# A change to a kernel

A Trainium2 kernel in raw Bass. Each change is traced through the code before it is run; then its result is given, and at the end why.

## The inputs

From the reference program:

~~~python
D_MODEL = 2048
BATCH = 1
SEQ = 256
DEPTH = 2
DEC_BATCH = 8
DEC_SEQ = 1
PAST_LEN = 2048
PAGE_SIZE = 128
HEAD_DIM = 128
N_MIX_HEADS = D_MODEL // HEAD_DIM
N_MEM_HEADS = 4
N_SELF_HEADS = N_MIX_HEADS - N_MEM_HEADS
KV_A = 2
G_A = N_SELF_HEADS // KV_A
KV_B = 4
G_B = N_SELF_HEADS // KV_B
IDX_HEADS = 16
IDX_DIM = 64
TOPK_MAX = 256
N_MEM = 256
N_GROUPS = 4
EXPERTS_PER_GROUP = 4
N_EXPERTS = N_GROUPS * EXPERTS_PER_GROUP
TOP_IN_GROUP = 2
D_EXPERT = D_MODEL // 4
Q_BLOCK = 128
N_A_LAYERS = (DEPTH + 1) // 2
N_B_LAYERS = DEPTH // 2
DN_ALPHA = (2 * DEPTH) ** 0.25
DN_BETA = (8 * DEPTH) ** -0.25
LN_EPS = 1e-5
NEG_INF = -1e30
FORGET_BIAS = 4.0
QS = N_SELF_HEADS * HEAD_DIM
QM = N_MEM_HEADS * HEAD_DIM
KA = KV_A * HEAD_DIM
KB = KV_B * HEAD_DIM
QI = IDX_HEADS * IDX_DIM
SPLIT_A = (QS, QS + KA, QS + 2 * KA, QS + 2 * KA + QI, QS + 2 * KA + QI + IDX_DIM,
           QS + 2 * KA + QI + IDX_DIM + IDX_HEADS)
COLS_A = SPLIT_A[-1] + QM
COLS_B = SPLIT_B[-1] + QM
~~~

The reference program's inputs, by name, type and shape:

~~~text
x_prompt: float32 [1, 256, 2048]
x_sample: float32 [8, 1, 2048]
mem_prompt: float32 [1, 256, 2048]
cache_a_k: float32 [1, 160, 128, 2, 128]
cache_a_v: float32 [1, 160, 128, 2, 128]
cache_a_ik: float32 [1, 160, 128, 64]
cache_b_k: float32 [1, 160, 128, 4, 128]
cache_b_v: float32 [1, 160, 128, 4, 128]
cache_b_lf: float32 [1, 160, 128, 12]
cache_mem_k: float32 [2, 8, 256, 4, 128]
cache_mem_v: float32 [2, 8, 256, 4, 128]
page_table: int32 [8, 16]
w_in_a: float32 [1, 2048, 3664]
w_in_b: float32 [1, 2048, 3084]
b_f: float32 [1, 12]
w_mem_kv: float32 [2, 2048, 1024]
w_o: float32 [2, 2048, 2048]
ln1_g: float32 [2, 2048]
ln1_b: float32 [2, 2048]
ln2_g: float32 [2, 2048]
ln2_b: float32 [2, 2048]
w_r1: float32 [2, 2048, 4]
b_r1: float32 [2, 4]
w_r2: float32 [2, 4, 2048, 4]
b_r2: float32 [2, 4, 4]
w_gate: float32 [2, 16, 2048, 512]
w_up: float32 [2, 16, 2048, 512]
w_down: float32 [2, 16, 512, 2048]
~~~

## The kernel

This version passes the check below. Parts that the changes do not touch are left out, as marked.

~~~python
import concourse.bass as bass
from concourse import mybir
from contextlib import ExitStack
import numpy as np
F32 = mybir.dt.float32
BF16 = mybir.dt.bfloat16
I32 = mybir.dt.int32
ALU = mybir.AluOpType
ACT = mybir.ActivationFunctionType
AX = mybir.AxisListType
P = 128
D = 2048
KC = D // P
SEQ = 256
NB = 8
T = SEQ + NB
PAGES = 16
# ... lines 18 to 20 left out
H = 12
HM = 4
IH = 16
# ... lines 24 to 29 left out
NE = 16
# ... lines 31 to 33 left out
MAX_EXTRA = 2 * T // (CAP + 1)
MAX_QUADS = QUADS + -(-MAX_EXTRA // 4)
# ... lines 36 to 41 stand in the diff
COLS_A, COLS_B = 3664, 3084
IK_EARLY = 6
# ... lines 44 to 46 left out
def const_table():
    parts, at = [], 0
    def add(name, a):
        nonlocal at
        full = np.zeros((P, a.shape[1]), np.float32)
        full[:a.shape[0]] = a
        CONST[name] = (at, a.shape[1])
        parts.append(full)
        at += a.shape[1]
# ... lines 56 to 59 left out
    add("before", (i[:, None] < i[None, :]).astype(np.float32))
    k = np.arange(SEQ)
# ... lines 62 to 69 stand in the diff
    for b in range(NB):
# ... lines 71 to 77 left out
    j = np.arange(2 * HM)
    add("fold4", np.concatenate([(i[:, None] // 64 == j[None] // HM) &
# ... lines 80 to 86 stand in the diff
    add("entry_expert", np.broadcast_to(np.where(np.arange(ENTRIES) < NE, np.arange(ENTRIES), 0), (P, ENTRIES)))
    add("entry", np.broadcast_to(np.arange(ENTRIES - NE), (P, ENTRIES - NE)))
# ... lines 89 to 109 left out
        before = self.used[s]
# ... lines 111 to 129 left out
def step_kernel(nc, i, o):
    with ExitStack() as ctx:
        sems = {}
        def S(name):
            if name not in sems:
                sems[name] = ctx.enter_context(nc.semaphore(name))
            return sems[name]
        def sb(name, cols, dt=F32, rows=P):
            return ctx.enter_context(nc.sbuf_tensor(name, [rows, cols], dt))
        ring = [sb(f"ring{k}", UNIT) for k in range(RING)]
        X = sb("X", KC * T)
# ... lines 141 to 145 left out
        wr = sb("wr", KC * 20)
        ARENA = 17160
        arena = sb("arena", ARENA)
        B = [ctx.enter_context(nc.psum_tensor(f"bank{k}", [P, 512], F32)) for k in range(8)]
        def cst(name, rows=P, lo=0):
            a, n = CONST[name]
            return consts[lo:lo + rows, a:a + n]
        ident = cst("ident")
        def ar(at, n, rows=P):
            return arena[0:rows, at:at + n]
        Xc = [X[:, c * T:(c + 1) * T] for c in range(KC)]
        Ac = [AT[:, c * T:(c + 1) * T] for c in range(KC)]
        Xv = X[:, :].rearrange("p (c t) -> p c t", t=T)
# ... lines 159 to 161 left out
        lay = []
        for layer in range(2):
# ... lines 164 to 177 left out
            if layer == 0:
# ... lines 179 to 185 stand in the diff
            if layer == 1:
                a.vT = a.S[:, 0:nk * T]
            work = place(5120)
            a.KTs = work[:, 0:1024]
            a.KN = a.KTs
            a.qiT = work[:, 1024:1024 + 8 * T]
            a.LF = work[:, 1024:1024 + PAGES * P]
# ... lines 193 to 199 stand in the diff
            a.PTn = work[0:NB, 2112:2112 + P]
            a.sc = [work[:, 2240 + 512 * k:2752 + 512 * k] for k in range(3)]
# ... lines 202 to 224 left out
            a.st = place(16)
# ... lines 226 to 255 stand in the diff
        M.LE = ar(at, ENTRIES); at += ENTRIES
        M.d3 = ar(at, 12); at += 12
        M.g3 = ar(at, 12); at += 12
        M.no = ar(at, 8); at += 8
# ... lines 260 to 266 left out
        for layer in range(2):
# ... lines 268 to 278 left out
        def arrived(eng, layer, name, k=0):
# ... lines 280 to 282 left out
        def leave(mm, layer, name, k=0):
            mm.then_inc(free(layer, units[layer][name, k][0]), 1)
        def left(eng, layer, name, k=0):
            s, _, v, _ = units[layer][name, k]
# ... lines 287 to 291 left out
        def load_pages(eng, regs, sem, b, first, n, cache, dst):
            w = min(n, 8)
            for g in range(first, first + n, w):
                eng.reg_load(regs[0:w], ptab[0:1, b * PAGES + g:b * PAGES + g + w])
                for k in range(w):
# ... lines 297 to 307 stand in the diff
            sp.dma_start(consts[:, :], i["consts"]).then_inc(S("consts_in"), 16)
# ... lines 309 to 421 left out
        def _(pool):
            for layer in range(2):
                a = lay[layer]
                if layer == 0:
                    pool.memset(a.QIz, 0.0).then_inc(S("zeroed"), 1)
                else:
                    pool.wait_ge(S("ln_out"), 2 * KC)
                    pool.memset(a.LF.rearrange("p (g r) -> p g r", r=32)[:, :, 0:8], 0.0).then_inc(S("zeroed"), 1)
# ... lines 430 to 439 stand in the diff
            def bump(name, k=1):
# ... lines 441 to 497 left out
            def indexer(a):
# ... lines 499 to 510 left out
                pe.transpose(B[6][0:NB, P:P + 64], a.KI[0:64, SEQ:T], ident[0:64, 0:64]).then_inc(S("kiwi_rows"), 1)
# ... lines 512 to 514 left out
                pe.wait_ge(S("wblock_copied"), 1)
# ... lines 516 to 521 stand in the diff
                        pe.wait_ge(S("ixp_relu"), n - 1)
                    for s in range(2):
                        mm = pe.matmul(B[4 + 2 * (n % 2) + s][:, 0:SEQ],
# ... lines 525 to 543 stand in the diff
                    if j:
# ... lines 545 to 573 stand in the diff
                rows(4)
                pe.wait_ge(S("ix_rows_copied"), 5)
            def forget_gates(a):
                u = arrived(pe, 1, "f")
                for c in range(KC):
                    pe.wait_ge(S("ln_out"), KC + c + 1)
# ... lines 580 to 625 left out
                def product(g):
                    q, j, kv = groups[g]
                    pe.wait_ge(S("ks_copied"), base + 4 * g + 4)
                    if layer == 0 and g < 8 and kv == 0:
                        pe.wait_ge(S("mask_added"), j + 1)
                    for s in range(4):
                        mm = pe.matmul(B[j][32 * s:32 * s + 32, :],
                                       a.Qz[:, (kv * NB + 4 * q + s) * 32:(kv * NB + 4 * q + s + 1) * 32],
                                       a.KTk[(4 * g + s) % 6], start=(q == 0 and kv == 0),
                                       stop=(q == 1 and kv == a.nk - 1))
                        if kv == a.nk - 1 and s < per_unit:
                            leave(mm, layer, "k", per_unit * (4 * q + j) + s)
                    return mm
# ... lines 639 to 688 left out
            def attention(layer, a):
# ... lines 690 to 787 left out
                for n in range(22):
# ... lines 789 to 805 left out
                    elif n >= 3 and n % 2:
# ... lines 807 to 821 stand in the diff
                    pe.wait_ge(S(f"scatter_added_l{layer}"), n_quad * 32 + (c + 1))
                    mm = pe.matmul(B[0][:, 0:T], cst("mean"), Xc[c], start=(c == 0), stop=(c == KC - 1))
                mm.then_inc(S("ln_mean"), 1)
# ... lines 825 to 832 left out
            def mix(layer):
                k_ln = 2 * layer
                for k in range(4):
                    bank0 = 4 * (k % 2)
                    for half in range(2):
                        u = arrived(pe, layer, "o", 2 * k + half)
                        if k >= 2 and half == 0:
                            pe.wait_ge(S("mixed"), 12 * layer + 4 * (k - 1))
                        if k == 1 and half == 0:
                            pe.wait_ge(S("sums_read"), layer + 1)
                        for f in range(4):
                            for c in range(8):
# ... lines 845 to 866 stand in the diff
                    mm = pe.transpose(B[6][:, j * 80:(j + 1) * 80], u[0:80, j:j + 4 * (P - 1) + 1:4], ident[0:80, 0:80])
                leave(mm, layer, "r")
            def last_rows():
                for t in range(3):
                    rows = P if t < 2 else NB
# ... lines 872 to 915 stand in the diff
                        if q >= 4:
# ... lines 917 to 926 stand in the diff
                        slots = [moe_unit(layer, 12 * a + first + 2 * half + s, it)[0:2] for s in range(2)]
                        for slot, v in slots:
                            pe.wait_ge(full(layer, slot), v)
# ... lines 930 to 1029 left out
        def _(act):
# ... lines 1031 to 1034 left out
            def copy(out, in_, scale=1.0):
                return act.activation(out, in_, ACT.Copy, scale=scale)
# ... lines 1037 to 1057 left out
            def indexer(a):
# ... lines 1059 to 1069 left out
                for k in range(2):
                    load_ik(range(0, 3) if k == 0 else range(3, IK_EARLY))
                    slab(0, "qi", k, heads(a.qiT[:, k * 4 * T:(k + 1) * 4 * T], 4), T)
# ... lines 1073 to 1081 stand in the diff
                        act.wait_ge(S("ixp_added"), n - 1)
# ... lines 1083 to 1085 left out
                    r.then_inc(S("ixp_relu"), 1)
                def relu(j):
                    w = 512 if j < 4 else 1
                    act.wait_ge(S("ix_scores"), j + 1)
                    if j:
                        act.wait_ge(S("ix_rows"), j)
                    act.activation(a.tb[:, 0:w], (B[2 + j % 2] if j < 4 else B[4])[:, 0:w], ACT.Relu,
                                   scale=64 ** -0.5).then_inc(S("ix_relu"), 1)
                def rows(j):
# ... lines 1095 to 1108 stand in the diff
                rows(4)
            def diagonal(tile, offset, p0, rows, dims):
                v = tile[p0:p0 + rows, offset:offset + 1]
                return bass.AP(tensor=v.tensor, offset=v.offset, ap=[list(v.ap[0])] + [[s, n] for s, n in dims])
            def forget_gates(a):
# ... lines 1114 to 1121 left out
                copy(a.lfn[:, 0:2 * H], B[5][:, 0:2 * H]).then_inc(S("lf_nat"), 1)
                copy(a.lfn[0:NB, 2 * H:3 * H], B[5][0:NB, 2 * H:3 * H]).then_inc(S("lf_nat"), 1)
                copy(a.cq, B[5][:, 3 * H:5 * H], -1.0).then_inc(S("lf_nat"), 1)
                act.wait_ge(S("lf_nat"), 3)
                store(o["b_lf_p"][0, 0].rearrange("(t p) d -> p t d", p=P),
# ... lines 1127 to 1133 stand in the diff
                    dims = [(1, a.G), (4 * 32 + H, 2), (32, 4)]
                    copy(diagonal(a.Qz, kv * NB * 32 + 8 + a.G * kv, 0, P, dims),
                         src.rearrange("p h (q s) -> p h q s", s=4)).then_inc(S("qz_built"), 1)
                src = a.qmT[:, :].rearrange("p (h t) -> p h t", t=T)[:, :, SEQ:T]
                copy(diagonal(a.Qmz, 0, 0, P, [(NB * 32 + 1, HM), (32 + 4, NB)]), src).then_inc(S("qz_built"), 1)
            def sample_scores(layer, a):
                nm, rs = a.st[:, 8:10], a.st[:, 10:12]
                base, n_self = layer * KT_STEPS, NB * a.nk * 4
# ... lines 1142 to 1206 left out
            def squares(k):
                load_table(ACT.Sqrt)
                for c in range(KC):
                    act.wait_ge(S("ln_centred"), 16 * k + c + 1)
                    if 16 * k + c >= 4:
                        act.wait_ge(S("ln_square_used"), 16 * k + c - 3)
                    act.activation(M.sq[c % 4], Xc[c], ACT.Square).then_inc(S("ln_square"), 1)
                act.wait_ge(S("ln_var"), k + 1)
                act.activation(M.rstd, M.rstd, ACT.Sqrt).then_inc(S("ln_std"), 1)
                load_table(ACT.Exp)
# ... lines 1217 to 1226 left out
            def token_rows():
                for t in range(3):
                    rows = P if t < 2 else NB
                    for q in range(4):
                        n = 4 * t + q + 1
# ... lines 1232 to 1261 stand in the diff
                        copy(M.xsT[:, 512 * q:512 * (q + 1)], B[2 + q % 4][:, :]).then_inc(sm("gather_copied"), 1)
                def exp_gate(it, a):
                    for k in (2, 3):
                        slot, _, v = moe_unit(layer, 12 * a + k, it)
                        act.wait_ge(free(layer, slot), v)
# ... lines 1267 to 1270 left out
                def rows_out(it, a):
                    for q in range(4):
                        if q < 3:
                            act.wait_ge(sm("down_ready"), it * 6 + (3 * a + q + 1))
                        else:
                            for s in range(2):
                                slot, _, v = moe_unit(layer, 12 * a + 10 + s, it)
# ... lines 1278 to 1369 left out
        def _(dve):
            chain = [0]
            def link(ins):
                chain[0] += 1
                ins.then_inc(S("dve_chain"), 1)
                dve.wait_ge(S("dve_chain"), chain[0])
# ... lines 1376 to 1502 left out
            def router_weights(layer):
                dve.wait_ge(S("bias_in"), 80)
                dve.wait_ge(S("lnp_copied"), 1)
# ... lines 1506 to 1512 stand in the diff
                dve.sem_inc(S("sums_read"), 1)
            def mix(layer):
                k_ln = 2 * layer
                for k in range(3):
                    left(dve, layer, "o", 2 * k + 1)
                    for f in range(4):
# ... lines 1519 to 1538 stand in the diff
                dve.tensor_scalar(M.rstd, M.rstd, EPS, None, ALU.add).then_inc(S("ln_var"), 1)
                shift(layer, 0)
                dve.wait_ge(S("ln_std"), k_ln + 1)
                link(dve.reciprocal(M.rstd, M.rstd))
# ... lines 1543 to 1557 stand in the diff
                    dve.tensor_tensor(Xc[c], Xc[c], B[0][:, 0:T], ALU.subtract).then_inc(S("ln_centred"), 1)
                dve.wait_ge(S("ln_square_used"), 16 * (k + 1))
                dve.tensor_scalar(M.rstd, B[1][:, 0:T], EPS, None, ALU.add).then_inc(S("ln_var"), 1)
                dve.wait_ge(S("ln_std"), k + 1)
                link(dve.reciprocal(M.rstd, M.rstd))
                for c in range(KC):
                    dve.tensor_tensor(Xc[c], Xc[c], M.rstd, ALU.mult).then_inc(S("ln_normed"), 1)
            def route(layer):
                v3 = lambda x, n: x.rearrange("p (t k) -> p t k", k=n)
# ... lines 1567 to 1624 stand in the diff
                link(dve.tensor_scalar(slot, slot, -1.0, None, ALU.add))
# ... lines 1626 to 1669 left out
                def link(ins, done):
                    lk.n += 1
                    ins.then_inc(sm("quad_chain"), 1)
                    dve.wait_ge(sm("quad_chain"), done * lk.per + (lk.base + lk.n))
                def pick(done):
                    link(dve.tensor_tensor(sel12, cst("slot").unsqueeze(1).broadcast_to((P, 12, CAP)),
                                           M.d3.unsqueeze(2).broadcast_to((P, 12, CAP)), ALU.is_equal), done)
# ... lines 1677 to 1740 left out
LINKS_PER_QUAD = 12
# ... lines 1742 to 1767 left out
~~~

## The check

Each version is built for the chip and then run in the instruction-level simulator with its race detector on. The run must end, and the outputs must be finite and agree with the reference within bounds. A version can fail by a data race, a semaphore race, a deadlock, NaN or inf, wrong values, a read of memory that it has not written, or a refusal by the build. The simulator fills memory that was never written with NaN and refuses most reads of bytes that still belong to an earlier tile.

## Change 1, to the kernel above

~~~diff
--- before.py
+++ after.py
@@ -36,6 +36,7 @@
 ENTRIES = 4 * (MAX_QUADS + 1)
 CHUNKS = -(-T // CAP) - 1
 RING, UNIT = 6, 4096
+N_ITEMS = 10
 ITEMS = [("self", t, hp, P * (t + 1)) for t in range(2) for hp in range(6)] + \
         [("mem", t, hp, SEQ) for t in range(2) for hp in range(2)]
 KT_STEPS = NB * 2 * 4 + 2 * NB
@@ -62,8 +63,9 @@
     add("causal", np.concatenate([np.where(k[None] <= (i + P * t)[:, None], 0.0, NEG) for t in range(2)], 1))
     add("dist", np.concatenate([(i + P * t)[:, None] - k[None] for t in range(2)], 1))
     add("slot", np.broadcast_to(np.arange(CAP), (P, CAP)))
-    rep16 = np.zeros((IH, P))
+    rep16 = np.zeros((P, P))
     rep16[np.arange(P) % IH, i] = 1
+    rep16[64:64 + NB] = i[:NB, None] < i[None, :] % 64
     add("rep16", rep16)
     add("own16", (i[:, None] // IH == np.arange(NB)[None]).astype(np.float32))
     rep12, own12 = np.zeros((H, P)), np.zeros((P, NB))
@@ -80,7 +82,7 @@
                                  (i[:, None] % 32 == HM * (2 * m + j[None] // HM) + j[None] % HM)
                                  for m in range(NB // 2)], 1))
     add("first", np.broadcast_to(np.tile([4.0, 3.0, 2.0, 1.0], 3), (P, 12)))
-    add("valid", np.stack([np.ones(P), np.ones(P), i < NB], 1))
+    add("valid", np.stack([np.ones(P), np.ones(P), i % 64 < NB], 1))
     e, c = np.divmod(np.arange(NE * CHUNKS), CHUNKS)
     add("chunk_base", np.broadcast_to(CAP * (c + 1.0), (P, NE * CHUNKS)))
     add("chunk_expert", np.broadcast_to(e.astype(np.float32), (P, NE * CHUNKS)))
@@ -179,7 +181,6 @@
                 a.vT = place(nk * T)
             a.VN = place(2 * a.W)
             a.VNs = place(a.W, NB)
-            a.memK_at = at
             a.memK = place(HM * SEQ)
             a.memV = place(2 * 512)
             a.S = place(L1 + 3)
@@ -193,7 +194,9 @@
             a.KTk = [work[:, 512 * k:512 * k + 512] for k in range(6)]
             a.Qz = work[:, 3072:3072 + nk * NB * 32]
             a.Qmz = work[:, 4096:4096 + HM * NB * 32]
-            a.QIz = a.Qmz
+            a.KTi = [work[:, x:x + 512] for x in (0, 512, 3136, 3648, 4160)]
+            a.QIz = work[:, 4672:4672 + P]
+            a.kin = work[:, 4800:4804]
             a.mvT = a.Qmz
             a.PT = work[:, 0:PAGES * P]
             a.PTm = work[:, 2048:2112]
@@ -226,30 +229,32 @@
             lay.append(a)
         M = Lay()
         at = 0
-        M.xtok = ar(at, 3 * D); at += 3 * D
-        M.lgT = ar(at, T, 20); at += T
-        M.lg = ar(at, 60); at += 60
-        M.a4 = [ar(at + 12 * k, 12) for k in range(8)]; at += 96
-        M.w16 = [ar(at + 48 * k, 48) for k in range(4)]; at += 192
-        M.c1 = [ar(at + 3 * k, 3) for k in range(12)]; at += 36
-        at = lay[1].memK_at
-        assert 3 * D + 648 <= at
+        M.xtok = ar(at, 3 * D)
+        parts = ar(at, 15 * D // 4).bitcast(BF16); at += 15 * D // 4
+        M.part = [[parts[:, (3 * t + k) * D:(3 * t + k + 1) * D] for k in range(3)] for t in range(2)]
+        M.part.append([parts[:, 6 * D + k * D // 2:6 * D + (k + 1) * D // 2] for k in range(3)])
         M.xsT = AT[:, 0:KC * 2 * P]
-        at += 2048
+        M.ys = ar(at, D)
+        M.rest = [ar(at + 512 * k, 512) for k in range(4)]; at += D
+        M.sel = ar(at, 3 * P).bitcast(BF16); at += 3 * P
+        M.sg = ar(at, 6 * P); at += 6 * P
         M.ex = ar(at, 512); at += 512
         M.hh = ar(at, 512); at += 512
-        M.hT = ar(at, 512); at += 1024
-        M.ys = ar(at, D); at += D
-        M.sel = ar(at, 6 * P); at += 6 * P
-        M.sg = ar(at, 6 * P); at += 6 * P
+        M.hT = ar(at, 512); at += 512
         M.sq = [ar(at + T * k, T) for k in range(4)]
         M.rstd = ar(at + 4 * T, T)
         M.ind = ar(at, (ENTRIES - NE) * NE * CHUNKS)
         assert (ENTRIES - NE) * NE * CHUNKS <= 3 * T
         M.gt = [ar(at + (3 + k) * T, T) for k in range(2)]; at += 5 * T
         M.sh = ar(at, T); at += T
-        M.wrg = ar(at, KC * 20); at += KC * 20
+        M.sqs = ar(at, T); at += T
+        M.wrg = ar(at, KC * 20 + 108); at += KC * 20 + 108
         M.lb = ar(at, 4, 20); at += 4
+        M.lgT = ar(at, T, 20); at += T
+        M.lg = ar(at, 60); at += 60
+        M.a4 = [ar(at + 12 * k, 12) for k in range(10)]; at += 120
+        M.w16 = [ar(at + 48 * k, 48) for k in range(4)]; at += 192
+        M.c1 = [ar(at + 3 * k, 3) for k in range(12)]; at += 36
         M.cnt = ar(at, 16); at += 16
         M.fl = [ar(at + 64 * k, 64) for k in range(4)]; at += 256
         M.LB = ar(at, ENTRIES); at += ENTRIES
@@ -297,11 +302,16 @@
                     page = eng.snap(regs[k], min_val=0, max_val=N_POOL - 1)
                     eng.dma_start(dst(g + k), cache[bass.ds(page, 1)].rearrange("a p w -> (a p) w")).then_inc(sem, 16)
         def row_item(n):
-            q, t = divmod(n, 3)
-            rows = P if t < 2 else NB
-            g, h = divmod(q, 2)
-            block = M.xtok[0:rows, t * D + 1024 * g:t * D + 1024 * (g + 1)].rearrange("r (j p) -> r j p", j=8)
-            return q, t, rows, block[:, :, 64 * h:64 * (h + 1)]
+            if n < 8:
+                q, t = divmod(n, 2)
+                g, h = divmod(q, 2)
+                cols = slice(1024 * g, 1024 * (g + 1))
+            else:
+                q, t, h, cols = 3, 2, n - 8, slice(0, 1024)
+            blocks = [M.part[t][k][:, cols].rearrange("r (j p) -> r j p", j=8) for k in range(3)]
+            return q, t, [x[:, :, 64 * h:64 * (h + 1)] for x in blocks]
+        def by8(x):
+            return x.rearrange("r (j p) -> r j p", j=8)
         block = ctx.enter_context(nc.Block())
         @block.sync
         def _(sp):
@@ -430,10 +440,20 @@
                 pool.wait_ge(S("memory_done"), layer + 1)
                 pool.memset(a.Qz, 0.0).then_inc(S("zeroed"), 1)
                 pool.memset(a.Qmz, 0.0).then_inc(S("zeroed"), 1)
-                pool.wait_ge(S("mixed"), 12 * (layer + 1))
-                pool.memset(M.lg, 0.0).then_inc(S("zeroed"), 1)
-        ZERO = [1, 3, 4, 7, 8]
-        ZERO_LF = 5
+                base = N_ITEMS * layer
+                for n in range(N_ITEMS + 1):
+                    if n < N_ITEMS:
+                        _, _, out = row_item(n)
+                        pool.wait_ge(S("high_made"), base + n + 1)
+                        rest = by8(M.rest[n % 4])
+                        pool.tensor_tensor(rest, rest, out[0], ALU.subtract).then_inc(S("rest_made"), 1)
+                    if n:
+                        _, _, out = row_item(n - 1)
+                        pool.wait_ge(S("mid_made"), base + n)
+                        pool.tensor_tensor(out[2], by8(M.rest[(n - 1) % 4]), out[1], ALU.subtract)\
+                            .then_inc(S("low_made"), 1)
+        ZERO = [1, 3, 6]
+        ZERO_LF = 4
         @block.tensor
         def _(pe):
             cnt = {}
@@ -516,6 +536,11 @@
                 for k in range(2):
                     slab(0, "qi", k, Xc, T)
                 slabs_done()
+                q = a.qiT.rearrange("p (c t) -> p c t", t=T)[:, :, SEQ:T]
+                for s in range(2):
+                    mm = pe.matmul(B[0][64 * s:64 * s + 64, 0:64], ident[:, 64 - 64 * s:128 - 64 * s], q,
+                                   start=True, stop=True)
+                mm.then_inc(S("qi_swapped"), 1)
                 for n in range(16):
                     t, c = divmod(n, 8)
                     if n >= 2:
@@ -525,19 +550,18 @@
                                        a.qiT[64 * s:64 * s + 64, c * T + t * P:c * T + (t + 1) * P],
                                        a.KI[64 * s:64 * s + 64, 0:SEQ], start=True, stop=True)
                     mm.then_inc(S("ixp_scores"), 1)
-                pe.wait_ge(S("qiz_built"), 2)
+                pe.wait_ge(S("qiz_built"), 6)
                 pe.wait_ge(S("ixp_relu"), 16)
                 pe.wait_ge(S("ik_in"), 16 * PAGES * IK_EARLY)
                 late = arrived(pe, 0, "ik")
-                def product(n):
-                    j, b = divmod(n, NB)
-                    pe.wait_ge(S("kt_copied"), n + 1)
-                    if b == 0 and j >= 2:
+                def product(j):
+                    pe.wait_ge(S("kt_copied"), 4 * j + 4)
+                    if j >= 2:
                         pe.wait_ge(S("ix_relu"), j - 1)
-                    mm = pe.matmul(B[2 + j % 2][:, :], a.QIz[:, b * P:(b + 1) * P],
-                                   a.KTs[:, 512 * (n % 2):512 * (n % 2) + 512], start=(b == 0), stop=(b == NB - 1))
-                    if b == NB - 1:
-                        mm.then_inc(S("ix_scores"), 1)
+                    for g in range(4):
+                        mm = pe.matmul(B[2 + j % 2][32 * g:32 * g + 32, :], a.QIz[:, 32 * g:32 * g + 32],
+                                       a.KTi[(4 * j + g) % 5], start=True, stop=True)
+                    mm.then_inc(S("ix_scores"), 1)
                 def rows(j):
                     w = 512 if j < 4 else 1
                     pe.wait_ge(S("ix_relu"), j + 1)
@@ -545,29 +569,28 @@
                         pe.wait_ge(S("ix_rows_copied"), j)
                     pe.matmul(B[5][0:NB, 0:w], a.Wb, a.tb[:, 0:w], start=True, stop=True)\
                       .then_inc(S("ix_rows"), 1)
-                for n in range(32):
-                    j, b = divmod(n, NB)
+                for n in range(16):
+                    j, g = divmod(n, 4)
                     bump("kt")
-                    if n >= 2:
-                        pe.wait_ge(S("kt_copied"), n - 1)
+                    if n >= 3:
+                        pe.wait_ge(S("kt_copied"), n - 2)
                     for pg in range(4):
-                        keys, at = (a.IK, b * PAGES * 64) if b < IK_EARLY else (late, (b - IK_EARLY) * PAGES * 64)
-                        at += (4 * j + pg) * 64
                         for s in range(2):
-                            mm = pe.matmul(B[n % 2][64 * s:64 * s + 64, pg * P:(pg + 1) * P],
+                            b = 2 * g + s
+                            keys, at = (a.IK, b * PAGES * 64) if b < IK_EARLY else (late, (b - IK_EARLY) * PAGES * 64)
+                            at += (4 * j + pg) * 64
+                            mm = pe.matmul(B[(0, 1, 6)[n % 3]][64 * s:64 * s + 64, pg * P:(pg + 1) * P],
                                            keys[:, at:at + 64], ident, start=True, stop=True)
                     mm.then_inc(S("kt_ready"), 1)
-                    if n:
-                        product(n - 1)
-                        if n % NB == 1 and n > NB:
-                            rows(j - 1)
-                product(31)
-                for b in range(NB):
-                    if b == 0:
-                        pe.wait_ge(S("ixp_relu"), 16)
-                    mm = pe.matmul(B[4][:, 0:1], a.QIz[:, b * P:(b + 1) * P], a.KI[:, SEQ + b:SEQ + b + 1],
-                                   start=(b == 0), stop=(b == NB - 1))
-                    if b == 0:
+                    if n % 4 == 0 and n:
+                        product(j - 1)
+                    if n % 4 == 2 and j:
+                        rows(j - 1)
+                product(3)
+                for g in range(4):
+                    mm = pe.matmul(B[4][32 * g:32 * g + 32, 0:1], a.QIz[:, 32 * g:32 * g + 32], a.kin[:, g:g + 1],
+                                   start=True, stop=True)
+                    if g == 0:
                         leave(mm, 0, "ik")
                 mm.then_inc(S("ix_scores"), 1)
                 rows(3)
@@ -807,15 +830,15 @@
                         fold((n - 3) // 2)
                 pe.wait_ge(S("p_out_copied"), base + len(ITEMS))
                 pe.wait_ge(S("at_done"), layer + 1)
-            def squares(k, cs, logits=False):
+            def squares(k, cs):
                 for c in cs:
                     pe.wait_ge(S("ln_square"), 16 * k + c + 1)
                     pe.matmul(B[1][:, 0:T], cst("mean"), M.sq[c % 4], start=(c == 0), stop=(c == KC - 1))\
                       .then_inc(S("ln_square_used"), 1)
-                    if logits:
-                        mm = pe.matmul(B[2][0:20, 0:T], M.wrg[:, 20 * c:20 * c + 20], Xc[c], start=(c == 0), stop=(c == KC - 1))
-                        if c == KC - 1:
-                            mm.then_inc(S("ln_sums"), 1)
+            def raw_logits(layer, cs):
+                for c in cs:
+                    mm = pe.matmul(B[2][:, 0:T], M.wrg[:, 20 * c:20 * c + P], Xc[c], start=(c == 0), stop=(c == KC - 1))
+                return mm
             def layer_norm(k, n_quad):
                 layer = k // 2
                 for c in range(KC):
@@ -845,22 +868,22 @@
                                 mm = pe.matmul(B[bank0 + f][:, 0:T], u[:, c * 512 + f * P:c * 512 + (f + 1) * P],
                                                Ac[8 * half + c], start=(half == 0 and c == 0),
                                                stop=(half == 1 and c == 7))
-                            if k == 3 and half == 1 and f < 3:
-                                if f == 0:
-                                    pe.wait_ge(S("wr_scaled"), layer + 1)
-                                squares(k_ln, range(4 * f, 4 * f + 4), True)
+                            if k == 3 and half == 1 and f == 2:
+                                pe.wait_ge(S("squares_summed"), layer + 1)
+                                pe.matmul(B[1][:, 0:T], cst("mean"), M.sqs, start=True, stop=False)
+                                pe.wait_ge(S("wr_scaled"), 2 * (layer + 1))
+                                raw_logits(layer, range(12))
                         leave(mm, layer, "o", 2 * k + half)
                         if k == 0 and half == 0:
                             router_sums(layer)
                         if k == 3 and half == 0:
-                            pe.wait_ge(S("mixed"), 12 * (layer + 1))
-                            for c in range(12):
-                                mm = pe.matmul(B[0][:, 0:T], cst("mean"), Xc[c], start=(c == 0), stop=(c == 11))
-                            mm.then_inc(S("ln_mean"), 1)
+                            pe.wait_ge(S("rows_summed"), layer + 1)
+                            pe.matmul(B[0][:, 0:T], cst("mean"), M.sh, start=True, stop=True).then_inc(S("ln_mean"), 1)
                 for c in range(12, KC):
                     pe.wait_ge(S("ln_centred"), 16 * k_ln + c + 1)
                     pe.matmul(B[3][:, 0:T], cst("mean"), Xc[c], start=(c == 12), stop=(c == KC - 1))
-                    squares(k_ln, [c], True)
+                    mm = raw_logits(layer, [c])
+                squares(k_ln, range(12, KC))
             def router_weights(layer):
                 u = arrived(pe, layer, "r")
                 for j in range(4):
@@ -872,44 +895,54 @@
                     for q in range(4):
                         n = 4 * t + q + 1
                         if n > 4:
-                            pe.wait_ge(S("token_rows_copied"), 24 + n - 4)
+                            pe.wait_ge(S("token_rows_copied"), n - 4)
                         if t == 0:
                             pe.wait_ge(S("ln_out"), 3 * KC + 4 * q + 4)
                         for c in range(4):
                             mm = pe.transpose(B[2 + n % 4][0:rows, c * P:(c + 1) * P],
                                               Xc[4 * q + c][:, t * P:t * P + rows], ident)
                         mm.then_inc(S("last_rows"), 1)
-            def token_rows(layer, q):
-                pe.wait_ge(S("ln_out"), KC * 2 * layer + 4 * q + 4)
-                for n in range(3 * q, 3 * q + 3):
-                    _, t, rows, _ = row_item(n)
+            def token_rows(layer, items):
+                base = N_ITEMS * layer
+                for n in items:
+                    q, t, _ = row_item(n)
+                    pe.wait_ge(S("ln_out"), KC * 2 * layer + 4 * q + 4)
                     if n >= 3:
-                        pe.wait_ge(S("token_rows_copied"), 12 * layer + n - 2)
+                        pe.wait_ge(S("high_made"), base + n - 2)
                     for c in range(4):
-                        mm = pe.transpose(B[4 + n % 3][0:rows, c * P:(c + 1) * P],
-                                          Xc[4 * q + c][:, t * P:t * P + rows], ident)
+                        if t < 2:
+                            mm = pe.transpose(B[4 + n % 3][:, c * P:(c + 1) * P],
+                                              Xc[4 * q + c][:, t * P:(t + 1) * P], ident)
+                        else:
+                            for g in range(2):
+                                mm = pe.matmul(B[4 + n % 3][64 * g:64 * g + NB, c * P:(c + 1) * P],
+                                               Xc[8 * g + 4 * (n - 8) + c][:, SEQ:T], ident, start=True, stop=True)
                     mm.then_inc(S("token_rows"), 1)
             def experts(layer):
                 sm = lambda name: S(f"{name}_l{layer}")
                 pe.wait_ge(S("logits_copied"), layer + 1)
-                for t in range(3):
-                    rows = P if t < 2 else NB
-                    mm = pe.transpose(B[7][0:rows, 64 + 20 * t:84 + 20 * t], M.lgT[:, t * P:t * P + rows], ident[0:20, 0:20])
+                for t in range(2):
+                    pe.transpose(B[7][:, 64 + 20 * t:84 + 20 * t], M.lgT[:, t * P:(t + 1) * P], ident[0:20, 0:20])
+                for g in range(2):
+                    mm = pe.matmul(B[7][64 * g:64 * g + NB, 104:124], M.lgT[:, SEQ:T], ident[0:20, 0:20],
+                                   start=True, stop=True)
                 mm.then_inc(S("logit_rows"), 1)
-                for q in range(3):
-                    token_rows(layer, q)
+                token_rows(layer, range(6))
                 pe.wait_ge(S("chosen"), layer + 1)
                 sel = M.w16[0]
                 for t in range(4):
                     out = B[7][:, 16 * t:16 * t + 16]
                     for g in range(min(t + 1, 3)):
-                        rows = P if g < 2 else NB
-                        m = cst("before") if g == t else cst("ones")
-                        mm = pe.matmul(out, m[0:rows, :], sel[0:rows, 16 * g:16 * g + 16],
-                                       start=(g == 0), stop=(g == min(t, 2)))
+                        rows = slice(0, P if g < 2 else NB)
+                        m = cst("ones")[rows, :]
+                        if g == t:
+                            m = cst("before")
+                            if t == 2:
+                                m, rows = cst("rep16", NB, 64), slice(64, 64 + NB)
+                        mm = pe.matmul(out, m, sel[rows, 16 * g:16 * g + 16], start=(g == 0), stop=(g == min(t, 2)))
                 mm.then_inc(S("ranks"), 1)
-                token_rows(layer, 3)
-                pe.wait_ge(S("token_rows_copied"), 12 * (layer + 1))
+                token_rows(layer, range(6, N_ITEMS))
+                pe.wait_ge(S("low_made"), N_ITEMS * (layer + 1))
                 def gather(done):
                     pe.wait_ge(sm("chosen_slots"), done + 1)
                     for q in range(8):
@@ -917,10 +950,14 @@
                             pe.wait_ge(sm("gather_copied"), done * 8 + (q - 3))
                         for c in range(2):
                             for t in range(3):
-                                rows = P if t < 2 else NB
-                                at = t * D + (2 * q + c) * P
-                                mm = pe.matmul(B[2 + q % 4][:, c * 2 * P:(c + 1) * 2 * P], M.xtok[0:rows, at:at + P],
-                                               M.sel[0:rows, t * 2 * P:(t + 1) * 2 * P], start=(t == 0), stop=(t == 2))
+                                at = (2 * q + c) * P
+                                rows = slice(0, P)
+                                if t == 2:
+                                    rows, at = slice(64 * (q // 4), 64 * (q // 4) + NB), at % 1024
+                                for k in range(3):
+                                    mm = pe.matmul(B[2 + q % 4][:, c * 2 * P:(c + 1) * 2 * P],
+                                                   M.part[t][k][rows, at:at + P], M.sel[rows, t * 2 * P:(t + 1) * 2 * P],
+                                                   start=(t == 0 and k == 0), stop=(t == 2 and k == 2))
                         mm.then_inc(sm("gathered"), 1)
                 def gate_up(it, a, first, bank):
                     for half in range(2):
@@ -1073,9 +1110,14 @@
                 act.wait_ge(S("zeroed"), ZERO[0])
                 act.wait_ge(S("slab_copied"), 2)
                 q = a.qiT[:, 0:8 * T].rearrange("p (c t) -> p c t", t=T)[:, :, SEQ:T]
+                act.wait_ge(S("qi_swapped"), 1)
+                swapped = B[0][:, 0:64].rearrange("p (c b) -> p c b", b=NB)
                 for s in range(2):
-                    dst = diagonal(a.QIz, s, 64 * s, 64, [(2, 8), (P + IH, NB)])
-                    copy(dst, q[64 * s:64 * s + 64]).then_inc(S("qiz_built"), 1)
+                    half = slice(64 * s, 64 * s + 64)
+                    for x, odd in ((q, s), (swapped, 1 - s)):
+                        copy(diagonal(a.QIz, 16 * s + odd, 64 * s, 64, [(2, 8), (32, 4)]), x[half, :, s::2])\
+                            .then_inc(S("qiz_built"), 1)
+                    copy(a.kin[half, :], a.KI[half, SEQ + s:T:2]).then_inc(S("qiz_built"), 1)
                 for n in range(16):
                     act.wait_ge(S("ixp_scores"), n + 1)
                     if n >= 2:
@@ -1095,14 +1137,14 @@
                     w = 512 if j < 4 else 1
                     act.wait_ge(S("ix_rows"), j + 1)
                     copy(a.S[0:NB, 512 * j:512 * j + w], B[5][0:NB, 0:w]).then_inc(S("ix_rows_copied"), 1)
-                for n in range(32):
+                for n in range(16):
                     bump("kt")
                     act.wait_ge(S("kt_ready"), n + 1)
-                    copy(a.KTs[:, 512 * (n % 2):512 * (n % 2) + 512], B[n % 2][:, :]).then_inc(S("kt_copied"), 1)
-                    if n % NB == 0 and n:
-                        relu(n // NB - 1)
-                    if n % NB == 1 and n > 1:
-                        rows(n // NB - 1)
+                    copy(a.KTi[n % 5], B[(0, 1, 6)[n % 3]][:, :]).then_inc(S("kt_copied"), 1)
+                    if n % 4 == 1 and n > 1:
+                        relu(n // 4 - 1)
+                    if n % 4 == 3 and n > 4:
+                        rows(n // 4 - 1)
                 relu(3)
                 rows(3)
                 relu(4)
@@ -1127,7 +1169,7 @@
                       a.lfn[:, 0:2 * H].rearrange("p (t d) -> p t d", t=2))
                 store(o["b_lf_s"][0].rearrange("b a d -> (b a) d"), a.lfn[0:NB, 2 * H:3 * H])
             def pad_queries(layer, a):
-                act.wait_ge(S("zeroed"), ZERO[1] if layer == 0 else ZERO[3])
+                act.wait_ge(S("zeroed"), ZERO[1] if layer == 0 else ZERO[2])
                 act.wait_ge(S("slab_copied"), cnt["slab"])
                 for kv in range(a.nk):
                     src = a.qT[:, :].rearrange("p (h t) -> p h t", t=T)[:, kv * a.G:(kv + 1) * a.G, SEQ:T]
@@ -1232,30 +1274,38 @@
                         act.wait_ge(S("last_rows"), n)
                         copy(M.xtok[0:rows, t * D + 512 * q:t * D + 512 * (q + 1)], B[2 + n % 4][0:rows, :])\
                             .then_inc(S("token_rows_copied"), 1)
-                    act.wait_ge(S("token_rows_copied"), 24 + 4 * t + 4)
+                    act.wait_ge(S("token_rows_copied"), 4 * t + 4)
                     dst = o["y_prompt"][0, t * P:(t + 1) * P, :] if t < 2 else o["y_sample"].rearrange("b a d -> (b a) d")
                     store(dst, M.xtok[0:rows, t * D:(t + 1) * D])
-            def row_copies(layer, q):
-                for n in range(3 * q, 3 * q + 3):
-                    _, _, rows, out = row_item(n)
-                    act.wait_ge(S("token_rows"), 12 * layer + n + 1)
-                    src = B[4 + n % 3][0:rows, :].rearrange("r (p j) -> r j p", j=8)
-                    copy(out, src).then_inc(S("token_rows_copied"), 1)
+            def row_parts(layer, items):
+                base = N_ITEMS * layer
+                for n in items:
+                    if n < N_ITEMS:
+                        _, _, out = row_item(n)
+                        act.wait_ge(S("token_rows"), base + n + 1)
+                        if n >= 4:
+                            act.wait_ge(S("low_made"), base + n - 3)
+                        src = B[4 + n % 3][:, :].rearrange("r (p j) -> r j p", j=8)
+                        copy(by8(M.rest[n % 4]), src)
+                        copy(out[0], src).then_inc(S("high_made"), 1)
+                    if n:
+                        _, _, out = row_item(n - 1)
+                        act.wait_ge(S("rest_made"), base + n)
+                        copy(out[1], by8(M.rest[(n - 1) % 4])).then_inc(S("mid_made"), 1)
             def experts(layer):
                 sm = lambda name: S(f"{name}_l{layer}")
                 def router_exp(k):
                     act.wait_ge(S("r_shifted"), 2 * layer + k + 1)
-                    act.activation(M.a4[k], M.a4[k], ACT.Exp).then_inc(S("r_exp"), 1)
+                    act.activation(M.a4[8 + k], M.a4[k], ACT.Exp).then_inc(S("r_exp"), 1)
                 affine(2 * layer, range(0, 4))
                 router_exp(0)
                 affine(2 * layer, range(4, 8))
-                row_copies(layer, 0)
+                row_parts(layer, range(2))
                 router_exp(1)
                 affine(2 * layer, range(8, 12))
-                row_copies(layer, 1)
-                row_copies(layer, 2)
+                row_parts(layer, range(2, 4))
                 affine(2 * layer, range(12, 16))
-                row_copies(layer, 3)
+                row_parts(layer, range(4, N_ITEMS + 1))
                 def gather_copies(done):
                     for q in range(8):
                         act.wait_ge(sm("gathered"), done * 8 + (q + 1))
@@ -1506,7 +1556,9 @@
                 dve.wait_ge(S("wr_copied"), layer + 1)
                 g = lnp[:, 16 * layer:16 * layer + KC].unsqueeze(2).broadcast_to((P, KC, 20))
                 v = lambda x: x.rearrange("p (c j) -> p c j", j=20)
-                dve.tensor_tensor(v(M.wrg), v(wr[:, :]), g, ALU.mult).then_inc(S("wr_scaled"), 1)
+                link(dve.memset(M.lg[:, 40:60], 0.0))
+                dve.memset(M.wrg[:, KC * 20:], 0.0).then_inc(S("wr_scaled"), 1)
+                dve.tensor_tensor(v(M.wrg[:, 0:KC * 20]), v(wr[:, :]), g, ALU.mult).then_inc(S("wr_scaled"), 1)
                 dve.wait_ge(S("router_sums"), layer + 1)
                 link(dve.tensor_scalar(M.lb[:, 0:1], B[7][0:20, 0:1], -1.0, None, ALU.mult))
                 link(dve.tensor_tensor(M.lb[:, 1:2], B[7][0:20, 1:2], rbias[:, layer:layer + 1], ALU.add))
@@ -1519,20 +1571,33 @@
                         c = 4 * k + f
                         dve.scalar_tensor_tensor(Xc[c], Xc[c], ALPHA, B[4 * (k % 2) + f][:, 0:T], ALU.mult, ALU.add)\
                            .then_inc(S("mixed"), 1)
+                    dve.wait_ge(S("mixed"), 12 * layer + 4 * k + 4)
+                    if k == 0:
+                        link(dve.tensor_tensor(M.sh, Xc[0], Xc[1], ALU.add))
+                    for c in range(4 * k + (0 if k else 2), 4 * k + 4):
+                        link(dve.tensor_tensor(M.sh, M.sh, Xc[c], ALU.add))
                     if k == 0:
                         router_weights(layer)
-                dve.wait_ge(S("mixed"), 12 * (layer + 1))
+                dve.sem_inc(S("rows_summed"), 1)
                 dve.wait_ge(S("ln_mean"), k_ln + 1)
                 link(dve.tensor_scalar(M.sh, B[0][:, 0:T], KC / 12.0, None, ALU.mult))
                 for c in range(12):
                     dve.tensor_tensor(Xc[c], Xc[c], M.sh, ALU.subtract).then_inc(S("ln_centred"), 1)
                 for c in range(12, KC):
                     link(dve.scalar_tensor_tensor(Xc[c], Xc[c], ALPHA, M.sh, ALU.mult, ALU.subtract))
+                for c in range(12):
+                    dve.wait_ge(S("ln_square"), 16 * k_ln + c + 1)
+                    if c == 0:
+                        dve.tensor_copy(M.sqs, M.sq[0]).then_inc(S("ln_square_used"), 1)
+                    else:
+                        dve.tensor_tensor(M.sqs, M.sqs, M.sq[c % 4], ALU.add).then_inc(S("ln_square_used"), 1)
+                    dve.wait_ge(S("ln_square_used"), 16 * k_ln + c + 1)
+                dve.sem_inc(S("squares_summed"), 1)
                 left(dve, layer, "o", 7)
                 for c in range(12, KC):
                     dve.tensor_tensor(Xc[c], Xc[c], B[c - 8][:, 0:T], ALU.add).then_inc(S("ln_centred"), 1)
                 dve.wait_ge(S("ln_centred"), 16 * k_ln + KC)
-                dve.wait_ge(S("ln_sums"), layer + 1)
+                dve.wait_ge(S("ln_square_used"), 16 * k_ln + KC)
                 link(dve.tensor_copy(M.sh, B[3][:, 0:T]))
                 link(dve.tensor_tensor(M.rstd, M.sh, M.sh, ALU.mult))
                 link(dve.scalar_tensor_tensor(M.rstd, M.rstd, -1.0, B[1][:, 0:T], ALU.mult, ALU.add))
@@ -1543,15 +1608,17 @@
                 link(dve.scalar_tensor_tensor(M.lgT, M.sh[0:20, :], M.lb[:, 0:1], B[2][0:20, 0:T], ALU.mult, ALU.add))
                 link(dve.tensor_tensor(M.lgT, M.lgT, M.rstd[0:20, :], ALU.mult))
                 dve.tensor_scalar(M.lgT, M.lgT, M.lb[:, 1:2], None, ALU.add).then_inc(S("logits_copied"), 1)
+            def quarter(q):
+                return Xv[:, 4 * q:4 * q + 4, :]
+            def four(x):
+                return x.unsqueeze(1).broadcast_to((P, 4, T))
             def shift(layer, q):
-                for c in range(4 * q, 4 * q + 4):
-                    dve.tensor_tensor(Xc[c], Xc[c], M.sh, ALU.subtract).then_inc(S("ln_shifted"), 1)
+                dve.tensor_tensor(quarter(q), quarter(q), four(M.sh), ALU.subtract).then_inc(S("ln_shifted"), 1)
             def normalise(layer, q):
                 if q:
                     shift(layer, q)
-                dve.wait_ge(S("ln_shifted"), 16 * layer + 4 * q + 4)
-                for c in range(4 * q, 4 * q + 4):
-                    dve.tensor_tensor(Xc[c], Xc[c], M.rstd, ALU.mult).then_inc(S("ln_normed"), 1)
+                dve.wait_ge(S("ln_shifted"), 4 * layer + q + 1)
+                dve.tensor_tensor(quarter(q), quarter(q), four(M.rstd), ALU.mult).then_inc(S("ln_normed"), 4)
             def layer_norm(k):
                 dve.wait_ge(S("ln_mean"), k + 1)
                 for c in range(KC):
@@ -1567,58 +1634,54 @@
                 b3 = lambda x, n: x.unsqueeze(2).broadcast_to((P, 3, n))
                 normalise(layer, 0)
                 dve.wait_ge(S("logit_rows"), layer + 1)
-                dve.wait_ge(S("zeroed"), ZERO[2] if layer == 0 else ZERO[4])
                 link(dve.tensor_copy(M.lg[:, 0:40], B[7][:, 64:104]))
-                link(dve.tensor_copy(M.lg[0:NB, 40:60], B[7][0:NB, 104:124]))
+                for g in range(2):
+                    link(dve.tensor_copy(M.lg[64 * g:64 * g + NB, 40:60], B[7][64 * g:64 * g + NB, 104:124]))
                 lg = v3(M.lg, 20)
-                gp, ep, og, t4, o1, o2, tmp, el = [v3(x, 4) for x in M.a4]
+                gp, ep, og, t4, o1, o2, tmp, el, ge, ee = [v3(x, 4) for x in M.a4]
                 mx, sm_, pg, v2, w1, w2, den, f1 = M.c1[0:8]
                 first = v3(cst("first"), 4)
-                def one_hot(out, x, m):
-                    link(dve.tensor_tensor(t4, x, b3(m, 4), ALU.is_equal))
-                    link(dve.tensor_tensor(t4, t4, first, ALU.mult))
+                v4 = lambda x: x.rearrange("p (t g e) -> p t g e", t=3, g=4)
+                by_group = lambda x: x.unsqueeze(3).broadcast_to((P, 3, 4, 4))
+                by_expert = lambda x: x.unsqueeze(2).broadcast_to((P, 3, 4, 4))
+                def first_of(out):
                     link(dve.tensor_reduce(f1, t4, AX.X, ALU.max))
                     link(dve.tensor_tensor(out, t4, b3(f1, 4), ALU.is_equal))
                 link(dve.tensor_reduce(mx, lg[:, :, 0:4], AX.X, ALU.max))
                 dve.tensor_tensor(gp, lg[:, :, 0:4], b3(mx, 4), ALU.subtract).then_inc(S("r_shifted"), 1)
-                normalise(layer, 1)
-                dve.wait_ge(S("r_exp"), 2 * layer + 1)
-                link(dve.tensor_reduce(sm_, gp, AX.X, ALU.add))
-                link(dve.tensor_reduce(mx, gp, AX.X, ALU.max))
-                link(dve.reciprocal(pg, sm_))
-                link(dve.tensor_tensor(pg, pg, mx, ALU.mult))
-                one_hot(og, gp, mx)
-                for g in range(4):
-                    e = lg[:, :, 4 + 4 * g:8 + 4 * g]
-                    w = og[:, :, g:g + 1].broadcast_to((P, 3, 4))
-                    link(dve.tensor_tensor(el if g == 0 else tmp, e, w, ALU.mult))
-                    if g:
-                        link(dve.tensor_tensor(el, el, tmp, ALU.add))
+                dve.wait_ge(S("r_shifted"), 2 * layer + 1)
+                link(dve.scalar_tensor_tensor(t4, gp, 0.0, first, ALU.is_equal, ALU.mult))
+                first_of(og)
+                sel, gate, slot, t16 = M.w16
+                link(dve.tensor_tensor(v4(t16), lg[:, :, 4:20].rearrange("p t (g e) -> p t g e", g=4), by_group(og), ALU.mult))
+                link(dve.tensor_reduce(el, t16.rearrange("p (t g e) -> p t e g", t=3, g=4), AX.X, ALU.add))
                 link(dve.tensor_reduce(mx, el, AX.X, ALU.max))
                 dve.tensor_tensor(ep, el, b3(mx, 4), ALU.subtract).then_inc(S("r_shifted"), 1)
-                normalise(layer, 2)
+                dve.wait_ge(S("r_shifted"), 2 * layer + 2)
+                normalise(layer, 1)
+                link(dve.scalar_tensor_tensor(t4, ep, 0.0, first, ALU.is_equal, ALU.mult))
+                first_of(o1)
                 dve.wait_ge(S("r_exp"), 2 * layer + 2)
-                link(dve.tensor_reduce(mx, ep, AX.X, ALU.max))
-                one_hot(o1, ep, mx)
-                link(dve.scalar_tensor_tensor(ep, o1, -2.0, ep, ALU.mult, ALU.add))
-                link(dve.tensor_reduce(v2, ep, AX.X, ALU.max))
-                one_hot(o2, ep, v2)
-                link(dve.tensor_tensor(den, mx, v2, ALU.add))
+                link(dve.tensor_reduce(sm_, ge, AX.X, ALU.add))
+                link(dve.reciprocal(pg, sm_))
+                link(dve.scalar_tensor_tensor(ee, o1, -2.0, ee, ALU.mult, ALU.add))
+                link(dve.tensor_reduce(v2, ee, AX.X, ALU.max))
+                link(dve.tensor_tensor(t4, ee, b3(v2, 4), ALU.is_equal))
+                link(dve.tensor_tensor(t4, t4, first, ALU.mult))
+                first_of(o2)
+                link(dve.tensor_scalar(den, v2, 1.0, None, ALU.add))
                 link(dve.reciprocal(den, den))
-                link(dve.tensor_tensor(den, den, pg, ALU.mult))
-                link(dve.tensor_tensor(w1, mx, den, ALU.mult))
-                link(dve.tensor_tensor(w2, v2, den, ALU.mult))
+                link(dve.tensor_tensor(w1, den, pg, ALU.mult))
+                link(dve.tensor_tensor(w2, v2, w1, ALU.mult))
                 link(dve.tensor_tensor(tmp, o1, b3(w1, 4), ALU.mult))
                 link(dve.tensor_tensor(t4, o2, b3(w2, 4), ALU.mult))
                 link(dve.tensor_tensor(tmp, tmp, t4, ALU.add))
                 link(dve.tensor_tensor(o1, o1, o2, ALU.add))
                 link(dve.tensor_tensor(o1, o1, b3(cst("valid"), 4), ALU.mult))
-                sel, gate, slot = M.w16[0], M.w16[1], M.w16[2]
-                for g in range(4):
-                    w = og[:, :, g:g + 1].broadcast_to((P, 3, 4))
-                    link(dve.tensor_tensor(v3(sel, 16)[:, :, 4 * g:4 * g + 4], o1, w, ALU.mult))
-                    link(dve.tensor_tensor(v3(gate, 16)[:, :, 4 * g:4 * g + 4], tmp, w, ALU.mult))
+                link(dve.tensor_tensor(v4(sel), by_expert(o1), by_group(og), ALU.mult))
+                link(dve.tensor_tensor(v4(gate), by_expert(tmp), by_group(og), ALU.mult))
                 dve.sem_inc(S("chosen"), 1)
+                normalise(layer, 2)
                 normalise(layer, 3)
                 dve.wait_ge(S("ranks"), layer + 1)
                 link(dve.scalar_tensor_tensor(slot, B[7][:, 0:48], 1.0, sel, ALU.add, ALU.mult))
~~~

### Trace

1. Hunks in order.
- `N_ITEMS = 10`.
- `rep16` becomes P×P with rows 64 to 71; `valid` becomes `i % 64 < NB`.
- `memK_at` goes. `KTi` (five slots), `QIz` (128 columns) and `kin` enter `work`.
- The M layout is rebuilt: bf16 `part` and `sel`, plus `rest`, `sqs` and a wider `wrg`.
- `row_item` is rewritten.
- Pool loses the `M.lg` memset and gains a subtract loop on `high_made`, `rest_made`, `mid_made` and `low_made`; `ZERO` shrinks.
- PE and ACT indexers use 16 steps over banks 0, 1 and 6, plus `qi_swapped`.
- LN squares and row sums move to DVE (`sqs`, `sh`).
- Token rows, ranks and gather use the split.
- `shift` and `normalise` act on quarters; routing arithmetic is rewritten.

2. Space. `parts` takes 0..7680; as bf16 that is 15360 elements, and 6·2048 + 3·1024 = 15360. `ys`/`rest` reach 9728, `sel` 10112, `sg` 10880, `ex`, `hh`, `hT` 12416, the sq block 13736, `sh` 14000, `sqs` 14264, `wrg` 14692, `lb` 14696, `lgT` 14960, `lg` 15020, `a4` 15140, `w16` 15332, `c1` 15368, `cnt` 15384, `fl` 15640. That leaves 1520 columns of 17160 for `LB`, `LE` and small fields, and the removed `memK_at` gap only helped the old layout. `ENTRIES` depends on unprinted lines, but nothing suggests hundreds.

3. `zeroed` counts. Layer 0: QIz 1, Qz 2, Qmz 3. Layer 1: LF 4, Qz 5, Qmz 6. `ZERO = [1, 3, 6]` and `ZERO_LF = 4` agree. `M.lg` columns 40:60 are now zeroed by `link(dve.memset(M.lg[:, 40:60], 0.0))`, on the engine that later fills them.

4. Is the packed query correct? Half s holds head 2c+s directly. `swapped` for s=0 uses `ident[:, 64:128]`, so partitions 64..127 land at 0..63. Columns are 32g + 16s + odd + 2c, and batches come from `s::2`, so batch 2g+s sits at rows 16·(2g+s)+head, matching `own16`. `qiz_built` gets 3 per half, 6 in all, as PE waits. Bank 0 is rewritten only after that wait.

5. Is a KTi slot overwritten too soon? ACT n=5 writes slot 0 after `kt_ready` 6. PE issued product(0) in trip 4, before that increment, and matmuls complete in order, as the Trainium skill's TensorE page states. n=9 reuses item 4 after product(1) in trip 8; n=13 reuses item 8 after product(2) in trip 12. Banks: trip n waits `kt_copied` n-2, so item n-3 is out. Bank 6 was last used by ixp scores, and `ixp_relu` 16 precedes.

6. Indexer deadlock? Trip 4: product(0) waits `kt_copied` 4, available from `kt_ready` 1..4. ACT n=5 relu(0) waits `ix_scores` 1, given in trip 4. PE trip 6 rows(0) waits `ix_relu` 1; ACT n=7 copies rows(0). The middle trips 8 to 11 repeat this. Last: relu(2) at n=13, PE rows(2) at n=14, ACT rows(2) at n=15, then the tails pair up. Closed. KTi at 3136..4672 clears `qiT` (ends 3136) and QIz (4672). Whether `a.tb` or the ixp relu buffers lie there is in omitted lines.

7. Row sums. k=0 makes `sh` from c=0..3, k=1 adds 4..7, k=2 adds 8..11, each linked after `mixed`. PE waits `rows_summed`, which also frees banks 0..3 before `B[0]`, `B[1]` and `B[2]` are written. DVE overwrites `sh` only after `ln_mean`.

8. Can `ln_square_used` be met by two engines' increments? DVE gives 1..12, waits for them, then does `sem_inc(S("squares_summed"), 1)`; PE waits that before its 13..16. The order is fixed. ACT c=12 needs 9 and c=15 needs 12, both from DVE. ACT c=12 also needs `ln_centred` 13, given after `left(..."o", 7)`, which PE reaches once `squares_summed` and `wr_scaled` arrive. Both precede it on DVE, so no cycle exists.
`raw_logits` reads Xc[0..11], ordered through ACT's `ln_centred` waits. The c=15 slice of `wrg` is 300..428, exactly the width, and its tail is memset. The final squares matmul follows all logits, so the dropped `ln_sums` is covered.

9. Pool and ACT split. ACT n=0: rest[0], high 1. n=1: high 2, waits rest_made 1, mid 1. Pool n=1 waits high 2, then mid 1, low 1. ACT n=4 waits low 1, which frees slot 0. n=9 waits low 6, which pool gives in trip 6 after high 7 and mid 6. n=10 waits rest 10 and makes mid 10; pool ends with low 10. Layer 1 uses base 10. The first ACT copy carries no increment, but ScalarE's queue is strict FIFO and the following copy increments; whether that publishes the first write rests on in-order completion. Pool touches only SBUF.

10. Are stale PSUM rows read? Items 8 and 9 write 8 rows at partitions 0 and 64 of banks 6 and 4, and ACT copies all 128. Items 5 and 6 filled those banks fully, so the bytes are finite, and gather takes only rows `64 * (q // 4)` plus eight. Columns: item 8+h holds features 1024g+512h, matching `at % 1024`.

11. Ranks. For t=2, `rep16` rows 64..71 give j < i%64, so both copies rank alike; totals at t=3 use eight rows, so nothing is counted twice. Other uses of `rep16` are unprinted. Three bf16 parts carry about 24 bits, and a one-hot bf16 `sel` is exact.

12. Routing. `ge` is exp(gp) with maximum 1, so pg = 1/sum. w1 = pg/(1+v2) and w2 = v2·w1 equal the old formulas. The views have three free dimensions, which fits the Trainium skill's statement of `s3s3d3_tt`. ACT needs r_shifted 2 for `router_exp(1)`; DVE gives it without `r_exp`. Act's `affine` of 8..12 needs normalise 2, placed after `chosen`, whose `r_exp` 2 ACT issued earlier. No cycle.

13. `ln_shifted` gives four per layer, matching `4 * layer + q + 1`. `ln_normed` keeps 16 per layer norm through `then_inc(..., 4)`. The Trainium skill's main page says compute semaphores go by 1, so a step of 4 might be refused; whether the builder enforces that is not shown.

14. Final rows: `token_rows_copied` is now used only by the last rows, so n-4 and 4t+4 count from zero.

15. Weighing: no printed fault survives. The riskiest access is the five-slot KTi reuse, closed by `act.wait_ge(S("kt_ready"), n + 1)` behind the earlier product. Residual risks are the increment of 4, the unseen buffers near KTi and ACT's unincremented copy. The forecast is a pass.

Verdict before the run: it passes the check (chance of passing: 75 in 100).

### Result

The version failed with a data race.

~~~text
PsumBankConflict: PSUM bank conflict (core 0): PE WRITE(bank7) and the earlier PE WRITE(bank7) both use PSUM bank 7, partitions 0-31, and nothing orders them: the earlier instruction is PE instruction #2025 and engine PE is only synchronized with PE instructions through #2007. PSUM collision: two Tensor Engine matmuls from different row tiles (stationary operands at SBUF partitions 64 and 0, tiling mode 32x128) write the same PSUM bank quadrant (partitions 0-127 and 0-127) without ordering. The PE array runs different row tiles of one tiling mode concurrently; on trn2 this is NRT error 1004 (PSUM_COLLISION) at 4 or more fp32 columns per matmul and silently wrong sums at 1-2 columns.
Prior Instruction I-7200 :  PE Matmult out=[dt.float32@bank7_set+32:[[512, 128], [1, 16]]] in=[dt.float32@arena_set+1113412:[[17160, 8], [1, 16]], dt.float32@consts_set+144896:[[2239, 8], [1, 128]]] start_tensor_calc=False stop_tensor_calc=True tile_size=(32, 128) tile_position=(64, 0) 
Current Instruction I-7203 :  PE Matmult out=[dt.float32@bank7_set+48:[[512, 128], [1, 16]]] in=[dt.float32@arena_set+15172:[[17160, 8], [1, 16]], dt.float32@consts_set+256:[[2239, 8], [1, 128]]] start_tensor_calc=False stop_tensor_calc=True tile_size=(32, 128) tile_position=(0, 0)  update:S[ranks]++1
~~~

## Trying a fix

The message names two TensorE writes to bank 7. The prior one, I-7200, is `ranks` t=2, g=2: columns from 32, eight-row operands at partition 64, tile (64, 0). The current one, I-7203, is t=3, g=2: columns from 48, eight rows at partition 0, tile (0, 0), with the `ranks` increment. Both run in mode 32x128; two 128-row matmuls lie between, and PE waits for nothing after I-7200. Queue order does not protect different row tiles of one tiling mode in one PSUM bank quadrant. The change set this off with `m, rows = cst("rep16", NB, 64), slice(64, 64 + NB)`, leaving t=3 at partition 0. A repair can use one row tile. `sel` holds the decode choices at 64 to 71 too, so t=3 can read them there without a wait. Gather also alternates, but for q 4 to 7 `gather_copied` orders bank reuse; its next round likely rests on left-out waits.

~~~diff
--- before.py
+++ after.py
@@ -934,10 +934,10 @@
                     out = B[7][:, 16 * t:16 * t + 16]
                     for g in range(min(t + 1, 3)):
-                        rows = slice(0, P if g < 2 else NB)
+                        rows = slice(0, P) if g < 2 else slice(64, 64 + NB)
                         m = cst("ones")[rows, :]
                         if g == t:
                             m = cst("before")
                             if t == 2:
-                                m, rows = cst("rep16", NB, 64), slice(64, 64 + NB)
+                                m = cst("rep16", NB, 64)
                         mm = pe.matmul(out, m, sel[rows, 16 * g:16 * g + 16], start=(g == 0), stop=(g == min(t, 2)))
                 mm.then_inc(S("ranks"), 1)
~~~

Both eight-row matmuls of `ranks` now use tile (64, 0), so the named pair shares a row tile. Earlier logit rows at tile (0, 0) are ordered through `logit_rows` and `chosen`. The totals stay equal, since `valid` and the duplicated logits give partitions 64 to 71 the same choices, and `ones` serves all 128 rows. No count or space changes. Left-out code after `ranks`, such as scatter and repeated gathers, may hide a second fault; a pass is more likely. Chance of passing: 77 in 100.

The patched version passed the check.

The pass confirms that putting both eight-row `ranks` matmuls at tile (64, 0) removes the reported conflict and keeps the values within bounds; it was not run on a chip. The patch cures the fault: it adds no wait and gives up no overlap and no part of the change. That the next round of gather is safe still rests on left-out waits, a guess on which the patch does not depend.

## Why change 1 failed

The rule that decides the case is in the Trainium skill's PSUM page: different row tiles must not write one PSUM bank at the same time, and software has to order them. Disjoint columns do not help.

The two full-height matmuls for t=3, g=0 and g=1 stand between the pair. The checker does not count them as ordering. Whether the pair harms on a chip was not run.

Before the change, both g=2 matmuls took their operands from rows 0 to 7, hence one row tile.

The trace in hindsight. Step 11 failed. It stated "For t=2, `rep16` rows 64..71" and "totals at t=3 use eight rows", then checked only the values. It did not ask which eight rows, which row tile each matmul occupies, or what orders the two writes to bank 7. The printed `m, rows = cst("rep16", NB, 64), slice(64, 64 + NB)` beside `slice(0, P if g < 2 else NB)`, under one `B[7]`, showed the pair.

Step 10 quoted `64 * (q // 4)` in the gather but also skipped the row-tile question. Within one gather that place closes through `gather_copied`.

Step 5's use of in-order completion is sound: it places a matmul's reads before a later increment and does not concern two row tiles writing one bank. Step 15 was false in "no printed fault survives". Step 9 left the publication of ACT's unincremented copy open. The patched version keeps that copy and also `then_inc(S("ln_normed"), 4)`, so neither fails this check.

To carry over. When a change moves a short-K matmul operand to another SBUF start partition, list the row tile of every matmul that writes the same PSUM bank and quadrants. Two different row tiles of one tiling mode need an ordering between them beyond queue order, even with disjoint output columns.
